# A change to a kernel

A Trainium2 kernel in raw Bass. Each change is traced through the code before it is run; then its result is given, and at the end why.

## The inputs

From the reference program:

~~~python
D_MODEL = 1024
BATCH = 1
SEQ = 512
DEPTH = 2
GRID_W = 64
CTX_LEN = 256
D_SSM = 512
D_FNET = 512
SSM_GROUP = 16
N_SSM_GROUPS = D_SSM // SSM_GROUP
STATE = 64
N_FNET_HEADS = 4
FNET_HEAD = D_FNET // N_FNET_HEADS
D_FF = 2816
N_MOD = 9
EPS = 1e-6
DT_MIN = 1e-3
DT_MAX = 1e-1
POS_BASE = 10000.0
kernel_name = "hybrid_s5_fnet_macaron_adaln_block"
_drawn_inputs = setup_inputs
def setup_inputs(seed: int = 0) -> dict:
    key = jax.random.key(seed)
    ks = jax.random.split(key, 24)
    f32 = jnp.float32
    D = D_MODEL
    G, P, H = N_SSM_GROUPS, STATE, SSM_GROUP
    nrm = lambda k, shape, s: jax.random.normal(k, shape, f32) * s
    n_idx = jnp.arange(P, dtype=f32)
    return {
        "x": nrm(ks[0], (BATCH, SEQ, D), 1.0),
        "c": nrm(ks[1], (BATCH, D), 1.0),
        "ctx": nrm(ks[2], (BATCH, CTX_LEN, D), 1.0),
        "c_ctx": nrm(ks[3], (D,), 1.0),
        "w_ada": nrm(ks[4], (DEPTH, D, N_MOD * D), 0.5 * D ** -0.5),
        "b_ada": nrm(ks[5], (DEPTH, N_MOD * D), 0.01),
        "norm_g": 1.0 + nrm(ks[6], (DEPTH, 6, D), 0.02),
        "ffn1_gu": nrm(ks[7], (DEPTH, D, 2 * D_FF), D ** -0.5),
        "ffn1_down": nrm(ks[8], (DEPTH, D_FF, D), D_FF ** -0.5),
        "ffn2_gu": nrm(ks[9], (DEPTH, D, 2 * D_FF), D ** -0.5),
        "ffn2_down": nrm(ks[10], (DEPTH, D_FF, D), D_FF ** -0.5),
        "w_in": nrm(ks[11], (DEPTH, D, D_SSM + D_FNET), D ** -0.5),
        "w_out": nrm(ks[12], (DEPTH, D_SSM + D_FNET, D), (D_SSM + D_FNET) ** -0.5),
        "ssm_lam_re": -0.5 + nrm(ks[13], (DEPTH, 2, G, P), 0.01),
        "ssm_lam_im": math.pi * n_idx + nrm(ks[14], (DEPTH, 2, G, P), 0.01),
        "ssm_log_dt": jax.random.uniform(ks[15], (DEPTH, 2, G), f32, math.log(DT_MIN), math.log(DT_MAX)),
        "ssm_b_re": nrm(ks[16], (DEPTH, 2, G, P, H), (2 * H) ** -0.5),
        "ssm_b_im": nrm(ks[17], (DEPTH, 2, G, P, H), (2 * H) ** -0.5),
        "ssm_c_re": nrm(ks[18], (DEPTH, 2, G, H, P), 2 ** -0.5),
        "ssm_c_im": nrm(ks[19], (DEPTH, 2, G, H, P), 2 ** -0.5),
        "ssm_d": nrm(ks[20], (DEPTH, D_SSM), 1.0),
        "w_glu": nrm(ks[21], (DEPTH, D_SSM, D_SSM), D_SSM ** -0.5),
        "w_fmix": nrm(ks[22], (DEPTH, N_FNET_HEADS, FNET_HEAD, FNET_HEAD), FNET_HEAD ** -0.5),
    }
def setup_inputs(seed=0):
    import zlib
    import numpy as np
    out = dict(_drawn_inputs(seed))
    spreads = {}
    factors = {'b_ada': 3.746, 'norm_g': 4.388, 'ssm_lam_re': 8.0}
    for name, (base, spread) in spreads.items():
        noise = np.random.default_rng([zlib.crc32(name.encode()), seed]).standard_normal(out[name].shape)
        drawn = base * np.exp(spread * noise) if base else spread * noise
        out[name] = __import__('jax').numpy.asarray(drawn.astype(out[name].dtype))
    for name, factor in factors.items():
        out[name] = (out[name] * factor).astype(out[name].dtype)
    return out
~~~

## The kernel

This version passes the check below. Parts that the changes do not touch are left out, as marked.

~~~python
import math
from contextlib import ExitStack
import numpy as np
import concourse.bass as bass
from concourse import mybir
DEPTH, D, SEQ, CTX = 2, 1024, 512, 256
TOK = SEQ + CTX
FF = 2816
KC = D // 128
FC = FF // 128
NMOD = 9
EPS = 1e-6
# ... lines 13 to 27 left out
RAW_SLOTS, SPLIT_SLOTS = 3, 3
# ... lines 29 to 40 left out
def build(nc, x, c, ctx_in, c_ctx, w_ada, b_ada, norm_g, ffn1_gu, ffn1_down, ffn2_gu, ffn2_down, w_in, w_out,
# ... lines 42 to 56 left out
    wH = sb("wH", [128, SPLIT_SLOTS, 1024], 88, f32r)
    wL = sb("wL", [128, SPLIT_SLOTS, 1024], 100, f32r)
# ... lines 59 to 147 left out
    ps = stack.enter_context(nc.psum_tensor("ps", [128, 8, 512], f32))
# ... lines 149 to 170 left out
    ada_first = [sem(f"ada_first{i}") for i in range(6)]
# ... lines 172 to 176 left out
    ada_turned = sem("ada_turned")
    ada_taken = sem("ada_taken")
# ... lines 179 to 291 left out
    def make_norm(layer, k, tok0, weight, S=None):
        N = Section("post", {})
        N.spill = S.spill if S else None
        N.layer, N.k, N.tok0, N.weight = layer, k, tok0, weight
        return N
    def make_pre(layer, k, tok0):
        N = Section("pre", {})
        N.layer, N.k, N.tok0, N.sq = layer, k, tok0, sq
        N.banks = (4, 5) if k == 1 else (6, 7)
# ... lines 301 to 327 left out
    pres = [pre_first] + [p[3] for p in plan[:-1]]
    for p, pre, N in zip(plan, pres, [None] + [p[2] for p in plan]):
# ... lines 330 to 332 left out
        pre.after = N
# ... lines 334 to 354 left out
    def split_hi(act, n):
        if n >= NU:
            return
        act.wait_ge(raw_ready[n % RAW_SLOTS], 16 * (n // RAW_SLOTS + 1))
        if n >= SPLIT_SLOTS:
            act.wait_ge(w_used, n - SPLIT_SLOTS + 1)
        nc.scalar.activation(wH[:, n % SPLIT_SLOTS, :], raw[:, n % RAW_SLOTS, :], ACT.Copy).then_inc(w_hi, 1)
    def split_lo(dve, n):
# ... lines 363 to 365 left out
        nc.vector.tensor_tensor(wL[:, n % SPLIT_SLOTS, :], raw[:, n % RAW_SLOTS, :],
                                wH[:, n % SPLIT_SLOTS, :].bitcast(f32), ALU.subtract).then_inc(w_lo, 1)
    def three(pairs, dst, first, last):
        n = 0
        for wh, wl, xh, xl in pairs:
            for a, b in ((wh, xh), (wh, xl), (wl, xh)):
                ins = nc.tensor.matmul(dst, a, b, start=first and n == 0, stop=last and n == 3 * len(pairs) - 1)
# ... lines 373 to 380 left out
    def wtile(n, cols=128):
        s = n % SPLIT_SLOTS
# ... lines 383 to 417 left out
    FIRST_RIDES = 8
# ... lines 419 to 432 left out
    def ada_steps(dve, R, first, last):
        before = STEPS * (R - FIRST_RIDES)
        w = adaW[:, R % 2]
        stt, ts_ = nc.vector.scalar_tensor_tensor, nc.vector.tensor_scalar
        for i in range(first, last):
# ... lines 438 to 441 left out
            if i == 0:
                dve.wait_ge(ada_ready[R % 2], 16 * ((R - FIRST_RIDES) // 2 + 1))
                ins = ts_(adaP[:], w[:, 0], siluC[:, 0, 0:1], None, ALU.mult)
            elif i == 1:
# ... lines 446 to 450 left out
        if last == STEPS:
            ada_block_sums(dve, R)
    def block_sums(R):
        at = 0 if R >= FIRST_RIDES + FFN_RIDES else 40 * RIDE
        return modraw[:, at:at + 8 * RIDE, :].rearrange("p a b -> p (a b)")[:, (R % 2) * 24:(R % 2) * 24 + 24]
    def fold(R):
        at = 8 * RIDE if R >= FIRST_RIDES + FFN_RIDES else 28 * RIDE
# ... lines 458 to 466 left out
    def ada_block_sums(dve, R):
        n = R - FIRST_RIDES
# ... lines 469 to 473 left out
    def ada_ride(pe, R, bank, col, between=None):
        pe.wait_ge(ada_first[R % 6], 16 * (R // 6 + 1))
# ... lines 476 to 494 left out
    def take_turned(act, R, bank, col):
        act.wait_ge(ada_turned, R + 1)
        nc.scalar.activation(modraw[:, R * RIDE:(R + 1) * RIDE, :],
                             ps[:, bank, col:col + 32 * RIDE].rearrange("p (a b) -> p a b", b=32)[:, :, 0:2], ACT.Copy)\
            .then_inc(ada_taken, 1)
    def ada_columns(pe, R, bank, col):
        pe.wait_ge(ada_sums, R - FIRST_RIDES + 1)
        pe.wait_ge(fold_made, 1 + R // (FIRST_RIDES + FFN_RIDES))
# ... lines 503 to 507 left out
    def take_columns(act, R, bank, col):
# ... lines 509 to 513 left out
        ins.then_inc(ada_taken, 1)
    def take_columns_late(dve, R, bank, col):
# ... lines 516 to 519 left out
        ins.then_inc(ada_taken, 1)
    def tile_slot(F, g):
        return g % F.slots
    def wait_tile(pe, F, g):
        if g < 4:
            pair, part = 0, g
        elif (g - 4) % 12 < 4 and g < 4 + 12 * (NPH - 1):
# ... lines 527 to 536 left out
    def ffn_tensor(pe, F, pre):
# ... lines 538 to 566 left out
        def last_down():
# ... lines 568 to 570 left out
            def part(m, wh, wl, s, first, last):
                for h, (t0, w) in enumerate(halves(F.tok0)):
                    ins = three([(wh[:, m, :], wl[:, m, :], midH[:, s, t0:t0 + w], midL[:, s, t0:t0 + w])],
                                ps[:, 2 * tile_slot(F, g + m) + h, 0:w], first, last)
# ... lines 575 to 587 left out
            for h, (t0, w) in enumerate(halves(F.tok0)):
                for m in (KC - 2, KC - 1):
# ... lines 590 to 596 left out
                    elif m == KC - 2:
# ... lines 598 to 621 left out
    def ffn_scalar(act, F, N):
# ... lines 623 to 629 left out
        def gate(i, g, f, ride):
# ... lines 631 to 638 left out
            split_hi(act, F.base + i + 3)
        def up(i, f):
            act.wait_ge(up_read, F.n0["up_read"] + f + 1)
            nc.scalar.activation(midH[:, f % 4, F.tok0:TOK], midF[:, f % 2, F.tok0:TOK], ACT.Copy).then_inc(mid_hi, 1)
            split_hi(act, F.base + i + 3)
# ... lines 644 to 646 left out
        for s in range(NPH - 1):
# ... lines 648 to 654 left out
            split_hi(act, F.base + 8 + 6 * s + 3)
            split_hi(act, F.base + 9 + 6 * s + 3)
# ... lines 657 to 664 left out
    def ffn_vector(dve, F):
        if F.ride0 == FIRST_RIDES + FFN_RIDES:
# ... lines 667 to 681 left out
        def down(i, g, p, ride=None, last=None):
            for m in range(KC):
# ... lines 684 to 691 left out
                if last is not None and m < 4:
                    ada_steps(dve, last, KC + 2 * m, KC + 2 * m + 2)
# ... lines 694 to 697 left out
                if last is not None and m == LAST_RIDE_CHUNK:
                    take_columns_late(dve, last, 2 * tile_slot(F, g + m), TOK // 2)
# ... lines 700 to 712 left out
        for s in range(NPH - 1):
# ... lines 714 to 716 left out
            for j in range(2):
# ... lines 718 to 720 left out
                elif j and last_ride(F, s) is not None:
# ... lines 722 to 748 left out
        sp.wait_ge(h_lo, KC * F.pre.nth + KC)
        for i, (bt, ct) in enumerate(((b_re, c_re), (b_im, c_im))):
            sp.dma_start(brow[:, i], bt[l].rearrange("d (q g) p h -> (g p) (d q) h", g=2)).then_inc(rows, 16)
            sp.dma_start(crow[:, i], ct[l].rearrange("d (q g) h p -> (g h) (d q) p", g=8)).then_inc(rows, 16)
    def gen_columns(pe, S):
        pe.wait_ge(rows, S.n0["rows"] + 16 * 4)
        idv = ident[:].rearrange("r (a g h) -> r g a h", a=QP, g=2)
        for i in range(2):
            for b in range(2 * HC):
                for g2 in range(2):
                    ins = nc.tensor.matmul(ps[g2 * NST:(g2 + 1) * NST, 6 + i, b * NST:(b + 1) * NST], crow[:, i, b, :],
                                           idv[:, g2], start=True, stop=True)
        ins.then_inc(ct_ps, 1)
    def gen_take_columns(act, S):
        act.wait_ge(ct_ps, S.n0["ct_ps"] + 1)
        nc.scalar.activation(CTr[:].rearrange("p t h -> p (t h)"), ps[:, 6, :], ACT.Copy)
        nc.scalar.activation(CTi[:].rearrange("p t h -> p (t h)"), ps[:, 7, :], ACT.Copy, scale=-1.0).then_inc(ct, 1)
    def gen_turn(pe, S, i):
        pe.wait_ge(v_made, S.n0["v_made"] + i + 1)
        if i:
            pe.wait_ge(strip_taken, S.n0["strip_taken"] + i)
        else:
            pe.wait_ge(ct, S.n0["ct"] + 1)
        for a in range(2):
            for t in range(QP):
                ins = nc.tensor.transpose(ps[:, 6 + a, t * 128:(t + 1) * 128], gV[:, a, t, :], ident[:])
        ins.then_inc(vt_ps, 1)
    def gen_take_turned(act, l, S, i):
        act.wait_ge(vt_ps, S.n0["vt_ps"] + i + 1)
        nc.scalar.activation(gVT[:].rearrange("p a t c -> p a (t c)"), ps[:, 6:8, :], ACT.Copy).then_inc(vt, 1)
        act.wait_ge(vt, S.n0["vt"] + i + 1)
        act.dma_start(piece_of(VT_d, l, i, 128), gVT[:]).then_inc(vt_store, 16)
    def gen_lags(pe, S, i):
        q, d = divmod(i, 2)
        pe.wait_ge(vt, S.n0["vt"] + i + 1)
        pe.wait_ge(w_made, S.n0["w_made"] + i + 1)
        def lag_term(c0, c1, a, dd, rhs, first, last):
            for p in range(QP):
                for g2 in range(2):
                    half = slice(g2 * NST, (g2 + 1) * NST)
                    ins = nc.tensor.matmul(ps[32 * p:32 * p + 32, 6 + g2, c0:c1], Bw[half, a, dd, p, :], rhs(half, a, dd, p),
                                           start=first, stop=last)
            return ins
        def ahead(half, a, dd, p):
            return gW[half, a, p, 0:112]
        def behind(half, a, dd, p):
            return gW[half, a, p, 16:128]
        def centre(half, a, dd, p):
            return (CTr, CTi)[a][half, dd * NPAIR + q * QP + p, :]
        if d == 0:
            lag_term(T8 * GH, STRIP, 0, 0, ahead, True, False)
            ins = lag_term(T8 * GH, STRIP, 1, 0, ahead, False, True)
        else:
            lag_term(0, 112, 0, 1, behind, True, False)
            lag_term(0, 112, 1, 1, behind, False, True)
            lag_term(112, 128, 0, 0, centre, True, False)
            lag_term(112, 128, 1, 0, centre, False, False)
            lag_term(112, 128, 0, 1, centre, False, False)
            ins = lag_term(112, 128, 1, 1, centre, False, True)
        ins.then_inc(tz_ps, 1)
    def gen_take_lags(act, S, i):
        q, d = divmod(i, 2)
        act.wait_ge(tz_ps, S.n0["tz_ps"] + i + 1)
        if d == 0 and q:
            act.wait_ge(strip_store, S.n0["strip_store"] + 16 * QP * q)
        cols = slice(0, T8 * GH) if d else slice(T8 * GH, STRIP)
        nc.scalar.activation(strip[:, :, cols], ps[:, 6:8, cols], ACT.Copy).then_inc(strip_taken, 1)
    def spill_x(pool, S, pre):
        if pre.after:
            wait_x(pool, pre.after, POOL_CHUNKS[-1])
            wait_x(pool, pre.after, DVE_CHUNKS[-1])
# ... lines 820 to 825 stand in the diff
    def reload_x(pool):
        pool.dma_start(xT[:].rearrange("p k t -> p (k t)"), x_d).then_inc(x_back, 16)
    def gen_pool(pool, F):
        l, S = F.layer, F.gen
        tt = nc.gpsimd.tensor_tensor
        spill_x(pool, F, F.pre)
        plink(pool, nc.gpsimd.memset(Bw[:], 0.0))
        def level(i):
            if i == 0:
                return P8R[:, l * LD:(l + 1) * LD], P8I[:, l * LD:(l + 1) * LD]
            t = piv_top if i == NPIV - 1 else piv_low[:, i - 1]
            return t[:, 0, :], t[:, 1, :]
        pool.wait_ge(rows, S.n0["rows"] + 16 * 4)
        fr, fi = (x[:, l * LD:(l + 1) * LD].unsqueeze(2).broadcast_to([128, LD, GH]) for x in (cfR, cfI))
        t1, t2 = (gt[:, i].rearrange("p a c -> p (a c)").rearrange("p (t h) -> p t h", h=GH) for i in range(2))
        for a, b, o, op in ((0, 1, BbR, ALU.subtract), (1, 0, BbI, ALU.add)):
            plink(pool, tt(t1, brow[:, a], fr, ALU.mult))
            plink(pool, tt(t2, brow[:, b], fi, ALU.mult))
            plink(pool, tt(o[:], t1, t2, op))
        def four(x, t0):
            return x[:, t0:t0 + QP, :].unsqueeze(2).broadcast_to([128, QP, T8, GH])
        def powers(t, k0, k1, t0):
            c0 = l * LD + t0
            v = t[:, k0:k1 + 1, c0:c0 + QP] if k1 > k0 else t[:, k0:(k1 - 1 if k1 else None):-1, c0:c0 + QP]
            return v.rearrange("p k t -> p t k").unsqueeze(3).broadcast_to([128, QP, T8, GH])
        def tiles(x, a):
            return x[:, a].rearrange("p t (k h) -> p t k h", h=GH)
        def spread(dst, x, k0, k1, t0, signs, done):
            xr, xi = four(x[0], t0), four(x[1], t0)
            pr, pi = powers(LkR, k0, k1, t0), powers(LkI, k0, k1, t0)
            for u, v, o, op in ((xr, xi, 0, signs[0]), (xi, xr, 1, signs[1])):
                plink(pool, tt(tiles(gt, 0), u, pr, ALU.mult))
                plink(pool, tt(tiles(gt, 1), v, pi, ALU.mult))
                ins = tt(tiles(dst, o), tiles(gt, 0), tiles(gt, 1), op)
                if o == 0:
                    plink(pool, ins)
            ins.then_inc(done, 1)
        def state_in(i):
            q, d = divmod(i, 2)
            if i:
                pool.wait_ge(vt_ps, S.n0["vt_ps"] + i)
                pool.wait_ge(vt_store, S.n0["vt_store"] + 16 * i)
            k0, k1 = ((T8 - 1, 0), (0, T8 - 1))[d]
            spread(gV, (BbR, BbI), k0, k1, d * NPAIR + q * QP, (ALU.subtract, ALU.add), v_made)
        def state_out(i):
            q, d = divmod(i, 2)
            if i:
                pool.wait_ge(tz_ps, S.n0["tz_ps"] + i)
                pool.wait_ge(w_store, S.n0["w_store"] + 16 * i)
            else:
                pool.wait_ge(ct, S.n0["ct"] + 1)
            pool.wait_ge(v_made, S.n0["v_made"] + i + 1)
            if d == 0:
                for a, b in ((0, BbR), (1, BbI)):
                    for dd in range(2):
                        t0 = dd * NPAIR + q * QP
                        plink(pool, nc.gpsimd.tensor_copy(Bw[:, a, dd, :, 0:GH], b[:, t0:t0 + QP, :]))
            k0, k1 = ((1, T8), (T8, 1))[d]
            spread(gW, (CTr, CTi), k0, k1, d * NPAIR + q * QP, (ALU.add, ALU.subtract), w_made)
            pool.wait_ge(w_made, S.n0["w_made"] + i + 1)
            pool.dma_start(piece_of(W_d, l, i, 128), gW[:]).then_inc(w_store, 16)
        def skip_lag(q):
            pool.wait_ge(strip_taken, S.n0["strip_taken"] + 2 * q + 2)
            pool.wait_ge(v_made, S.n0["v_made"] + min(2 * q + 3, PIECES))
            plink(pool, tt(dterm[:], mask[:].unsqueeze(1).broadcast_to([128, 2, GH]),
                           skipD[:, :, l, q].unsqueeze(2).broadcast_to([128, 2, GH]), ALU.mult))
            at = strip[:, :, 112:128]
            plink(pool, tt(at, at, dterm[:], ALU.add))
            for p in range(QP):
                pool.dma_start(strip_d[l, q].rearrange("h (g w) -> h g w", g=QG)[:, 2 * p:2 * p + 2, :],
                               strip[32 * p:32 * p + GH]).then_inc(strip_store, 16)
# ... lines 897 to 974 left out
    def row_sums(pe, bank, squares, t0, t1, first, last):
        blocks = squares.rearrange("p (b q i) -> p q b i", q=4, i=32)
        b0, b1 = t0 // 128, t1 // 128
        for q in range(4):
            ins = nc.tensor.matmul(ps[32 * q:32 * q + 32, bank, 32 * b0:32 * b1], ones[:, 0:1].broadcast_to([128, 32]),
                                   blocks[:, q, b0:b1, :], start=first, stop=last)
        return ins
    def columns(dve, bank, tok0, dst):
        b = tok0 // 128
        return nc.vector.tensor_reduce(dst[:, b:6], ps[:, bank, 32 * b:192].rearrange("p (b i) -> p b i", i=32),
                                       mybir.AxisListType.X, ALU.max, apply_transpose=True)
    def spread_matmuls(pe, bank_ctx, bank_lat, tok0, columns):
        for b in range(tok0 // 128, TOK // 128):
            bank, col = (bank_ctx, b * 128) if b < 2 else (bank_lat, b * 128 - CTX)
            ins = nc.tensor.matmul(ps[:, bank, col:col + 128], columns[:, b:b + 1].broadcast_to([128, 128]), ident[:],
                                   start=True, stop=True)
        return ins
    def keep_clock(pe, count):
        for _ in range(count):
            nc.tensor.matmul(ps[:, 1, 0:128], ident[:], ident[:], start=True, stop=True)
    def post_tensor(pe, N, S):
        pe.wait_ge(sq_y, KC * N.nth + 6)
        pe.wait_ge(sum_y, N.nth + 1)
        row_sums(pe, 0, sumY[:], N.tok0, TOK, True, False)
        if N.tok0 == 0:
            for m in (KC - 2, KC - 1):
                pe.wait_ge(sq_half, 2 * N.nth + m - (KC - 2) + 1)
                row_sums(pe, 0, sq[:, m, :], 0, HALF, False, False)
        for m in (KC - 2, KC - 1):
            pe.wait_ge(sq_y, KC * N.nth + m + 1)
            ins = row_sums(pe, 0, sq[:, m, :], N.tok0 or HALF, TOK, False, m == KC - 1)
        ins.then_inc(ss_y, 1)
        keep_clock(pe, 3)
        pe.wait_ge(rs_y, N.nth + 1)
        spread_matmuls(pe, 2, 3, N.tok0, rstd).then_inc(bc_y, 1)
        if S.tag.startswith("f1"):
            head_weights(pe, S.gen)
        else:
            keep_clock(pe, 10)
        wait_x(pe, N, 0)
        keep_clock(pe, 3)
    def pre_tensor(pe, N):
        for m in range(KC):
            pe.wait_ge(sq_x, KC * N.nth + m + 1)
            ins = row_sums(pe, N.banks[0], N.sq[:, m, :], N.tok0, TOK, m == 0, m == KC - 1)
        ins.then_inc(ss_x, 1)
        if N.after:
            keep_clock(pe, 3)
            pre_spread(pe, N)
            keep_clock(pe, 4)
            pe.wait_ge(h_tmp, KC * N.nth + 1)
            keep_clock(pe, 3)
            pe.wait_ge(h_hi, KC * N.nth + 1)
            keep_clock(pe, 2)
    def pre_spread(pe, N):
        pe.wait_ge(rs_x, N.nth + 1)
        spread_matmuls(pe, *N.banks, N.tok0, rstdX).then_inc(bc_x, 1)
    def root(act, at, tok0, nth, ready, done):
        b = tok0 // 128
        act.wait_ge(ready, nth + 1)
        nc.scalar.activation(at[:, b:6], at[:, b:6], ACT.Sqrt, bias=ones[:, 1:2], scale=1.0 / D).then_inc(done, 1)
    def square_y(act, N, S, m):
        y_ready(act, S, m)
        nc.scalar.activation(sq[:, m, N.tok0:TOK], yT[:, m, N.tok0:TOK], ACT.Square).then_inc(sq_y, 1)
    def square_last(act, N, S):
        for m in (KC - 2, KC - 1):
            act.wait_ge(half_read, 2 * N.nth + m - (KC - 2) + 1)
            nc.scalar.activation(sq[:, m, 0:HALF], yT[:, m, 0:HALF], ACT.Square).then_inc(sq_half, 1)
        for m in (KC - 2, KC - 1):
            y_ready(act, S, m)
            nc.scalar.activation(sq[:, m, HALF:TOK], yT[:, m, HALF:TOK], ACT.Square).then_inc(sq_y, 1)
    def post_scalar(act, N, S):
        root(act, rstd, N.tok0, N.nth, cols_y, sd_y)
        for n in S.late:
            split_hi(act, n)
    def square_x(act, N, wait_chunk):
# ... lines 1051 to 1058 stand in the diff
                if m == 0 and N.tok0 == 0:
                    if v == CTXV:
                        act.wait_ge(h_tmp_ctx, N.nth + 1)
                    else:
                        act.wait_ge(h_tmp, KC * N.nth + 1)
                ins = nc.scalar.activation(hH[:, m, t0:t1], tmpN[:, m % 2, t0:t1], ACT.Identity,
                                           bias=coefS[:, m, v:v + 1])
                if m == 0 and N.tok0 == 0 and v == CTXV:
                    ins.then_inc(h_hi_ctx, 1)
            ins.then_inc(h_hi, 1)
    def mod_chunk(layer, i):
        at = (layer * NMOD + i) * KC
        return modraw[:, at:at + KC, :], adaB[:, at:at + KC].unsqueeze(2).broadcast_to([128, KC, 2])
    def g_chunk(layer, i):
        at = (layer * 6 + i) * KC
        return gT[:, at:at + KC].unsqueeze(2).broadcast_to([128, KC, 2])
    def coef_post(dve, N):
        a, b = mod_chunk(N.layer, 3 * N.k + 2)
        dlink(dve, nc.vector.tensor_tensor(coefP[:], a, b, ALU.add))
        dsync(dve)
        dlink(dve, nc.vector.scalar_tensor_tensor(coefP[:], coefP[:], N.weight, g_chunk(N.layer, 2 * N.k + 1),
                                                  ALU.mult, ALU.mult))
    def coef_pre(dve, N):
        a, b = mod_chunk(N.layer, 3 * N.k + 1)
        dlink(dve, nc.vector.tensor_tensor(coefA[:], a, b, ALU.add))
        dsync(dve)
        dlink(dve, nc.vector.scalar_tensor_tensor(coefA[:], coefA[:], 1.0, g_chunk(N.layer, 2 * N.k), ALU.add, ALU.mult))
        a, b = mod_chunk(N.layer, 3 * N.k)
        dlink(dve, nc.vector.tensor_tensor(coefS[:], a, b, ALU.add))
    def post_vector(dve, N, S):
        dve.wait_ge(ss_y, N.nth + 1)
        columns(dve, 0, N.tok0, rstd).then_inc(cols_y, 1)
        b = N.tok0 // 128
        dve.wait_ge(sd_y, N.nth + 1)
        nc.vector.reciprocal(rstd[:, b:6], rstd[:, b:6]).then_inc(rs_y, 1)
        dve.wait_ge(bc_y, N.nth + 1)
        wait_back(dve, N)
        dsync(dve)
        for m in range(KC):
            if m >= 2:
                wait_x(dve, N, m - 2)
            for t0, t1, v in token_segments(N.tok0):
                ins = nc.vector.scalar_tensor_tensor(tmpN[:, m % 2, t0:t1], yT[:, m, t0:t1], coefP[:, m, v:v + 1],
                                                     seg_ps(2, 3, v), ALU.mult, ALU.mult)
            ins.then_inc(y_norm, 1)
            if m in DVE_CHUNKS:
                dve.wait_ge(y_norm, KC * N.nth + m + 1)
                add_to_x(dve, nc.vector, N, m, x_new)
        for n in S.late:
            split_lo(dve, n)
    def flip_rows(dve, N):
        dve.wait_ge(ss_x, N.nth + 1)
        columns(dve, N.banks[0], N.tok0, rstdX).then_inc(cols_x, 1)
    def inverse_x(dve, N):
        dve.wait_ge(sd_x, N.nth + 1)
        b = N.tok0 // 128
        nc.vector.reciprocal(rstdX[:, b:6], rstdX[:, b:6]).then_inc(rs_x, 1)
    def pre_vector(dve, N):
        dve.wait_ge(bc_x, N.nth + 1)
        dsync(dve)
        def scaled(m, t0, t1, v):
            return nc.vector.scalar_tensor_tensor(tmpN[:, m % 2, t0:t1], xT[:, m, t0:t1], coefA[:, m, v:v + 1],
                                                  seg_ps(*N.banks, v), ALU.mult, ALU.mult)
        def low(m, t0, t1, v):
            return nc.vector.scalar_tensor_tensor(hL[:, m, t0:t1], tmpN[:, m % 2, t0:t1], coefS[:, m, v:v + 1],
                                                  hH[:, m, t0:t1].bitcast(f32), ALU.add, ALU.subtract)
        def rest(m):
            dve.wait_ge(h_hi, KC * N.nth + m + 1)
            for t0, t1, v in token_segments(N.tok0):
                ins = low(m, t0, t1, v)
            ins.then_inc(h_lo, 1)
        first = 0
        if N.tok0 == 0:
# ... lines 1132 to 1140 left out
            first = 2
        for m in range(first, KC):
# ... lines 1143 to 1157 left out
    def mix_sync(sp, M, pre):
# ... lines 1159 to 1166 left out
        def load_units(first, last):
            for i in range(first, last):
# ... lines 1169 to 1269 left out
    def mix_tensor(pe, M, pre):
# ... lines 1271 to 1362 left out
        def fourier_half(m):
# ... lines 1364 to 1366 left out
            elif m < 4:
# ... lines 1368 to 1406 left out
        if not tok0:
            n = 17
            pe.wait_ge(w_lo, M.base + n + 1)
            for h in range(2):
                for m in (KC - 2, KC - 1):
# ... lines 1412 to 1416 left out
                    elif m == KC - 2:
                        ins.then_inc(os_ps, 1)
            ins.then_inc(w_used, 1)
    def wait_out(eng, M, i):
        if i < 6:
            eng.wait_ge(of_read, M.n0["of_read"] + i + 1)
        elif i < 10:
            eng.wait_ge(sig, M.n0["sig"] + i - 5)
        elif i < 12:
# ... lines 1426 to 1444 left out
    def mix_scalar(act, M, N):
# ... lines 1446 to 1450 left out
        def proj(m):
# ... lines 1452 to 1466 left out
            if m + 3 < 8:
                split_hi(act, M.base + m + 3)
# ... lines 1469 to 1520 left out
        for i in range(8, 11):
            split_hi(act, M.base + i)
# ... lines 1523 to 1527 left out
        def take_fourier(m):
# ... lines 1529 to 1534 left out
            if m % 2:
                split_hi(act, M.base + n + 3)
        def gate(m):
# ... lines 1538 to 1546 left out
            if m % 2:
                split_hi(act, M.base + n + 3)
# ... lines 1549 to 1570 left out
        for m in range(KC if tok0 else KC - 2):
            square_y(act, N, M, m)
            if m % 2 and m < KC - 1:
                split_hi(act, M.base + 17 + m // 2)
# ... lines 1575 to 1700 left out
        rows = "l d (q g) p -> (l d q) (g p)"
        sp.dma_start(prow[0:64, 0, :], lam_re.rearrange(rows, g=2)).then_inc(s_par, 16)
        sp.dma_start(prow[64:128, 0, :], lam_im.rearrange(rows, g=2)).then_inc(s_par, 16)
        sp.dma_start(prow[0:96, 1, :], norm_g.rearrange("l i (m p) -> (l i m) p", p=128)).then_inc(s_par, 16)
        for l in range(DEPTH):
            sp.dma_start(prow[0:72, 2 + l, :], b_ada[l].rearrange("(m p) -> m p", p=128)).then_inc(s_par, 16)
        sp.dma_start(prow[0:8, 4, :], c.rearrange("a (m p) -> (a m) p", p=128)).then_inc(s_par, 16)
        sp.dma_start(prow[8:16, 4, :], c_ctx.rearrange("(m p) -> m p", p=128)).then_inc(s_par, 16)
        sp.dma_start(prow[16:24, 4, :], ssm_d.rearrange("l (m p) -> (l m) p", p=128)).then_inc(s_par, 16)
        swapped = prow[24:32, 4, :].rearrange("r (p g h) -> r p g h", g=2, h=GH)
        dv = ssm_d.rearrange("l (q p g h) -> g (l q) p h", p=QP, g=2, h=GH)
        for g in range(2):
            sp.dma_start(swapped[:, :, g, :], dv[1 - g]).then_inc(s_par, 16)
        for h in range(2):
            sp.dma_start(pdt[64 * h:64 * h + 64, 0:2], log_dt.rearrange("l d (q g) -> (l d q) g", g=2)).then_inc(s_par, 16)
        sp.dma_start(posR[:], pos_row).then_inc(s_pos, 16)
        sp.dma_start(posC[:], pos_col).then_inc(s_pos, 16)
        sp.dma_start(xin[:, 0:2, :], ctx_in[0].rearrange("(b p) d -> p b d", p=128)).then_inc(s_xin, 16)
        sp.dma_start(xin[:, 2:6, :], x[0].rearrange("(b p) d -> p b d", p=128)).then_inc(s_xin, 16)
    def start_pool(pool):
        nc.gpsimd.memset(ident[:], 0.0).then_inc(s_id, 1)
        nc.gpsimd.memset(ones[:], 1.0).then_inc(s_id, 1)
        nc.gpsimd.memset(modrow[:], 0.0).then_inc(s_id, 1)
        pool.wait_ge(s_id, 3)
        nc.gpsimd.affine_select(out=ident[:], in_=ident[:], compare_op=ALU.not_equal, fill=1.0, base=0,
                                pattern=[[-1, 128]], channel_multiplier=1).then_inc(s_id, 1)
        nc.gpsimd.memset(ones[:, 1:2], EPS).then_inc(s_id, 1)
        pool.wait_ge(s_id, 5)
        plink(pool, nc.gpsimd.tensor_tensor(mask[:], ident[:, 0:GH], ident[:, 32:32 + GH], ALU.add))
        plink(pool, nc.gpsimd.tensor_tensor(mask[:], mask[:], ident[:, 64:64 + GH], ALU.add))
        plink(pool, nc.gpsimd.tensor_tensor(mask[:], mask[:], ident[:, 96:96 + GH], ALU.add))
        for R in range(FIRST_RIDES):
            if R == 2:
                pool.wait_ge(s_xin, 32)
            if R >= 6:
                pool.wait_ge(ada_used, R - 5)
            pool.dma_start(ada_early[R], ada_source(0, R)).then_inc(ada_first[R % 6], 16)
    def start_tensor(pe):
        pe.wait_ge(s_id, 5)
        pe.wait_ge(s_par, 16 * 12)
        pe.wait_ge(s_dt, 1)
        nc.tensor.transpose(ps[:, 6, 0:128], prow[:, 0, :], ident[:])
        nc.tensor.transpose(ps[:, 6, 128:256], prow[:, 5, :], ident[:])
        nc.tensor.transpose(ps[:, 6, 256:352], prow[0:96, 1, :], ident[0:96, 0:96])
        nc.tensor.transpose(ps[:, 6, 384:416], prow[0:32, 4, :], ident[0:32, 0:32])
        for l in range(DEPTH):
            ins = nc.tensor.transpose(ps[:, 7, 128 * l:128 * l + 72], prow[0:72, 2 + l, :], ident[0:72, 0:72])
        ins.then_inc(s_parps, 1)
        pe.wait_ge(s_xin, 32)
        for m in range(KC):
            if m >= 2:
                pe.wait_ge(s_xctx, m - 1)
                pe.wait_ge(s_xlat, m - 1)
            for b in range(6):
                bank, col = (2 * (m % 2), b * 128) if b < 2 else (2 * (m % 2) + 1, b * 128 - CTX)
                ins = nc.tensor.transpose(ps[:, bank, col:col + 128], xin[:, b, m * 128:(m + 1) * 128], ident[:])
            ins.then_inc(s_xps, 1)
        pe.wait_ge(s_xctx, KC)
        pe.wait_ge(s_xlat, KC)
        pe.wait_ge(s_silu, 2)
        pe.wait_ge(s_parT, 3)
        pe.wait_ge(s_lam, 1)
        pre_tensor(pe, pres[0])
        for R in range(FIRST_RIDES):
            if R == 2:
                pre_spread(pe, pres[0])
            if R >= 4:
                pe.wait_ge(ada_rows, R - 3)
            turn = lambda: ada_turn(pe, R - 1, 4 + (R - 1) % 2, 128 * ((R - 1) // 2))
            ada_ride(pe, R, R % 4, 0, turn if R == COEF_RIDES else None)
# ... lines 1771 to 1776 stand in the diff
        act.wait_ge(s_parps, 1)
        nc.scalar.activation(lamT[:].rearrange("p a c -> p (a c)"), ps[:, 6, 0:256], ACT.Copy).then_inc(s_lam, 1)
        nc.scalar.activation(gT[:], ps[:, 6, 256:352], ACT.Copy).then_inc(s_parT, 1)
        nc.scalar.activation(adaB[:].rearrange("p (l m) -> p l m", l=DEPTH),
                             ps[:, 7, 0:256].rearrange("p (l m) -> p l m", l=DEPTH)[:, :, 0:72], ACT.Copy).then_inc(s_parT, 1)
        nc.scalar.activation(skipD[:].rearrange("p g l q -> p (g l q)"), ps[:, 6, 400:416], ACT.Copy).then_inc(s_parT, 1)
        for v in range(2):
            nc.scalar.activation(siluC[:, :, v], ps[:, 6, 384 + 8 * v:392 + 8 * v], ACT.Silu).then_inc(s_silu, 1)
        act.wait_ge(s_lam, 1)
        nc.scalar.activation(lt[:, 0, :], lamT[:, 1, 0:64], ACT.Exp).then_inc(s_trig, 1)
        nc.scalar.activation(r8[:], lamT[:, 1, 0:64], ACT.Exp, scale=float(T8)).then_inc(s_trig, 1)
        act.wait_ge(s_red, 1)
        nc.scalar.activation(lt[:, 3, :], lt[:, 2, :], ACT.Sin).then_inc(s_trig, 1)
        nc.scalar.activation(lt[:, 4, :], lt[:, 2, :], ACT.Sin, scale=0.5).then_inc(s_trig, 1)
        for m in range(KC):
            act.wait_ge(s_xps, m + 1)
            nc.scalar.activation(xT[:, m, 0:CTX], ps[:, 2 * (m % 2), 0:CTX], ACT.Copy).then_inc(s_xctx, 1)
# ... lines 1794 to 1808 stand in the diff
        dve.wait_ge(s_exp, 1)
        tt(prow[:, 5, :].rearrange("p (g s) -> p g s", g=2), prow[:, 0, :].rearrange("p (g s) -> p g s", g=2),
           pdt[:, 2:4].unsqueeze(2).broadcast_to([128, 2, NST]), ALU.mult).then_inc(s_dt, 1)
        dve.wait_ge(s_lam, 1)
        ang = lamT[:, 1, 64:128]
        def d(ins):
            dlink(dve, ins)
            dsync(dve)
        d(ts_(lt[:, 1, :], ang, 1.0 / TWO_PI, MAGIC, ALU.mult, ALU.add))
        d(ts_(lt[:, 1, :], lt[:, 1, :], MAGIC, None, ALU.subtract))
        d(stt(lt[:, 2, :], lt[:, 1, :], -PI_A, ang, ALU.mult, ALU.add))
        d(stt(lt[:, 2, :], lt[:, 1, :], -PI_B, lt[:, 2, :], ALU.mult, ALU.add))
        d(stt(lt[:, 2, :], lt[:, 1, :], -PI_C, lt[:, 2, :], ALU.mult, ALU.add))
        ts_(lt[:, 2, :], lt[:, 2, :], 3.1415925, -3.1415925, ALU.min, ALU.max).then_inc(s_red, 1)
        dve.wait_ge(s_id, 5)
        make_fold(dve, FIRST_RIDES)
        for m in range(KC):
            dve.wait_ge(s_xps, m + 1)
            if m == 0:
                dve.wait_ge(s_pos, 32)
            rows = SEQ // GRID_W
            if m < 4:
                pos = posR[:, m, :].unsqueeze(2).broadcast_to([128, rows, GRID_W])
            else:
                pos = posC[:, m - 4, :].unsqueeze(1).broadcast_to([128, rows, GRID_W])
            tt(xT[:, m, CTX:TOK].rearrange("p (r c) -> p r c", c=GRID_W),
               ps[:, 2 * (m % 2) + 1, 0:SEQ].rearrange("p (r c) -> p r c", c=GRID_W), pos, ALU.add).then_inc(s_xlat, 1)
        dve.wait_ge(s_trig, 4)
        mag, sn, sh, cs = lt[:, 0, :], lt[:, 3, :], lt[:, 4, :], lt[:, 5, :]
        t0, t1, t2, t3 = (lt[:, 6 + i, :] for i in range(4))
        d(tt(t0, sh, sh, ALU.mult))
        d(ts_(cs, t0, -2.0, 1.0, ALU.mult, ALU.add))
        dlink(dve, nc.vector.memset(LkR[:, 0, :], 1.0))
        dlink(dve, nc.vector.memset(LkI[:, 0, :], 0.0))
        dlink(dve, tt(LkR[:, 1, :], mag, cs, ALU.mult))
        d(tt(LkI[:, 1, :], mag, sn, ALU.mult))
        def product(o_r, o_i, ar, ai, br, bi):
            dlink(dve, tt(t0, ar, br, ALU.mult))
            dlink(dve, tt(t1, ai, bi, ALU.mult))
            dlink(dve, tt(t2, ar, bi, ALU.mult))
            d(tt(t3, ai, br, ALU.mult))
            dlink(dve, tt(o_r, t0, t1, ALU.subtract))
            d(tt(o_i, t2, t3, ALU.add))
# ... lines 1852 to 1857 stand in the diff
        d(tt(t1, li, li, ALU.mult))
        d(tt(t0, t0, t1, ALU.add))
        d(nc.vector.reciprocal(lt[:, 11, :], t0))
        dlink(dve, ts_(lt[:, 12, :], li, -1.0, None, ALU.mult))
        dsync(dve)
        product(lt[:, 13, :], lt[:, 14, :], lt[:, 10, :], LkI[:, 1, :], lr, lt[:, 12, :])
        dlink(dve, tt(cfR[:], lt[:, 13, :], lt[:, 11, :], ALU.mult))
        dlink(dve, tt(cfI[:], lt[:, 14, :], lt[:, 11, :], ALU.mult))
        product(lt[:, 13, :], lt[:, 14, :], cs, sn, cs, sn)
        product(lt[:, 15, :], lt[:, 16, :], lt[:, 13, :], lt[:, 14, :], lt[:, 13, :], lt[:, 14, :])
        product(lt[:, 13, :], lt[:, 14, :], lt[:, 15, :], lt[:, 16, :], lt[:, 15, :], lt[:, 16, :])
        dlink(dve, tt(t0, lt[:, 13, :], lt[:, 13, :], ALU.mult))
        d(tt(t1, lt[:, 14, :], lt[:, 14, :], ALU.mult))
        d(tt(t0, t0, t1, ALU.add))
        d(ts_(t0, t0, -0.5, 1.5, ALU.mult, ALU.add))
# ... lines 1873 to 1880 stand in the diff
        dve.wait_ge(ada_taken, 2 * KC // RIDE + 1)
        coef_pre(dve, pres[0])
        pre_vector(dve, pres[0])
    def end_tensor(pe, N):
        wait_x(pe, N, POOL_CHUNKS[-1])
        wait_x(pe, N, DVE_CHUNKS[-1])
        for b in range(4):
            if b >= 2:
                pe.wait_ge(s_ocp, b - 1)
            for m in range(KC):
                bank = 4 + 2 * (b % 2) + m // 4
                ins = nc.tensor.transpose(ps[:, bank, (m % 4) * 128:(m % 4) * 128 + 128],
                                          xT[:, m, CTX + b * 128:CTX + (b + 1) * 128], ident[:])
            ins.then_inc(s_ops, 1)
    def end_scalar(act, N):
        for b in range(4):
            act.wait_ge(s_ops, b + 1)
            bank = 4 + 2 * (b % 2)
            nc.scalar.activation(ostage[:, b, :], ps[:, bank:bank + 2, :].rearrange("p b c -> p (b c)"), ACT.Copy)\
                .then_inc(s_ocp, 1)
    def end_sync(sp):
        for b in range(4):
            sp.wait_ge(s_ocp, b + 1)
            sp.dma_start(out[0, b * 128:(b + 1) * 128, :], ostage[:, b, :]).then_inc(s_out, 16)
        sp.wait_ge(s_out, 64)
    with stack:
        block = stack.enter_context(nc.Block())
        @block.sync
        def _(sp):
            start_sync(sp)
            for (kind, S, _, _), pre in zip(plan, pres):
                (ffn_sync if kind == "ffn" else lambda e, s: mix_sync(e, s, pre))(sp, S)
            end_sync(sp)
        @block.gpsimd
        def _(pool):
            start_pool(pool)
            for (kind, S, N, nxt), pre in zip(plan, pres):
                if kind == "mix":
                    mix_pool(pool, S, pre)
                elif S.gen:
                    gen_pool(pool, S)
                add_squares(pool, N)
                post_pool(pool, N)
        @block.tensor
        def _(pe):
            start_tensor(pe)
            for (kind, S, N, nxt), pre in zip(plan, pres):
                (ffn_tensor if kind == "ffn" else mix_tensor)(pe, S, pre)
                post_tensor(pe, N, S)
                if nxt:
                    pre_tensor(pe, nxt)
            end_tensor(pe, plan[-1][2])
# ... lines 1933 to 1939 stand in the diff
                if nxt:
                    square_x(act, nxt, lambda m: wait_x(act, N, m))
                    root(act, rstdX, nxt.tok0, nxt.nth, cols_x, sd_x)
                    add_shift(act, nxt)
            end_scalar(act, plan[-1][2])
        @block.vector
        def _(dve):
            start_vector(dve)
            for (kind, S, N, nxt), pre in zip(plan, pres):
                if kind == "ffn":
                    ffn_vector(dve, S)
                else:
                    mix_vector(dve, S, pre)
                post_vector(dve, N, S)
                if nxt:
                    flip_rows(dve, nxt)
                    inverse_x(dve, nxt)
                    pre_vector(dve, nxt)
_INS = ['x', 'c', 'ctx', 'c_ctx', 'w_ada', 'b_ada', 'norm_g', 'ffn1_gu', 'ffn1_down', 'ffn2_gu', 'ffn2_down',
        'w_in', 'w_out', 'ssm_lam_re', 'ssm_lam_im', 'ssm_log_dt', 'ssm_b_re', 'ssm_b_im', 'ssm_c_re', 'ssm_c_im',
        'ssm_d', 'w_glu', 'w_fmix']
def shape_tables():
    quarter = D // 4
    omega = (np.float32(1.0) / (np.float32(10000.0) ** (np.arange(quarter, dtype=np.float32) / np.float32(quarter))))
    omega = omega.astype(np.float32)
    def code(n):
        ang = (np.arange(n, dtype=np.float32)[:, None] * omega[None, :]).astype(np.float32)
        enc = np.concatenate([np.sin(ang), np.cos(ang)], axis=-1).astype(np.float32)
        return np.ascontiguousarray(enc.T.reshape(4, 128, n).transpose(1, 0, 2))
    def dft(n):
        a = np.outer(np.arange(n), np.arange(n)) % n * (2 * np.pi / n)
        return np.cos(a) / np.sqrt(n), np.sin(a) / np.sqrt(n)
    def rows(m):
        n = m.shape[0]
        return m.reshape(n // 128, 128, n).transpose(1, 0, 2)
    cl, sl = dft(SEQ)
    cc, sc = dft(CTX)
    ch, sh = dft(128)
    lat = np.stack([rows(cl), rows(-sl)])
    cx = np.stack([rows(cc), rows(-sc)], axis=1)
    hd = np.stack([ch, sh], axis=1)
    return {"pos_row": code(SEQ // GRID_W), "pos_col": code(GRID_W), "dft_lat": lat, "dft_ctx": cx, "dft_head": hd}
def kernel(**inputs):
    import concourse.bacc as bacc
    from concourse.bass_utils import run_bass_kernel_spmd
    nc = bacc.Bacc("TRN2", target_bir_lowering=False, num_devices=1)
    arrays, args = {}, []
    tables = {k: np.ascontiguousarray(v, dtype=np.float32) for k, v in shape_tables().items()}
    for name in _INS + list(tables):
        a = np.ascontiguousarray(inputs[name]) if name in _INS else tables[name]
        arrays[f"in_{name}_dram"] = a
        args.append(nc.dram_tensor(f"in_{name}_dram", a.shape, mybir.dt.from_np(a.dtype), kind="ExternalInput").ap())
    args.append(nc.dram_tensor("out_0_dram", (1, SEQ, D), f32, kind="ExternalOutput").ap())
    build(nc, *args)
    r = run_bass_kernel_spmd(nc, [arrays], core_ids=[0])
    return r.results[0]["out_0_dram"]
~~~

## The check

Each version is built for the chip and then run in the instruction-level simulator with its race detector on. The run must end, and the outputs must be finite and agree with the reference within bounds. A version can fail by a data race, a semaphore race, a deadlock, NaN or inf, wrong values, a read of memory that it has not written, or a refusal by the build. The simulator fills memory that was never written with NaN and refuses most reads of bytes that still belong to an earlier tile.

## Change 1, to the kernel above

~~~diff
--- before.py
+++ after.py
@@ -820,6 +820,7 @@
         else:
             pool.wait_ge(s_xctx, KC)
             pool.wait_ge(s_xlat, KC)
+            pool.wait_ge(ada_first[(FIRST_RIDES - 1) % 6], 32)
         pool.dma_start(x_d, xT[:].rearrange("p k t -> p (k t)")).then_inc(x_spill, 16)
         pool.wait_ge(x_spill, 16 * S.spill)
         pool.wait_ge(h_lo, KC * pre.nth + KC)
@@ -1051,8 +1052,8 @@
         for m in range(KC):
             wait_chunk(m)
             nc.scalar.activation(N.sq[:, m, N.tok0:TOK], xT[:, m, N.tok0:TOK], ACT.Square).then_inc(sq_x, 1)
-    def add_shift(act, N):
-        for m in range(KC):
+    def add_shift(act, N, first=0, last=KC):
+        for m in range(first, last):
             if m or N.tok0:
                 act.wait_ge(h_tmp, KC * N.nth + m + 1)
             for t0, t1, v in token_segments(N.tok0):
@@ -1771,6 +1772,7 @@
             if R and R != COEF_RIDES:
                 turn()
         ada_turn(pe, FIRST_RIDES - 1, 4 + (FIRST_RIDES - 1) % 2, 128 * ((FIRST_RIDES - 1) // 2))
+        pe.wait_ge(ada_taken, FIRST_RIDES)
     def start_scalar(act):
         act.wait_ge(s_par, 16 * 12)
         nc.scalar.activation(pdt[:, 2:4], pdt[:, 0:2], ACT.Exp).then_inc(s_exp, 1)
@@ -1794,15 +1796,17 @@
         act.wait_ge(s_xctx, KC)
         square_x(act, pres[0], lambda m: act.wait_ge(s_xlat, m + 1))
         root(act, rstdX, pres[0].tok0, pres[0].nth, cols_x, sd_x)
-        for n in range(SPLIT_SLOTS):
-            split_hi(act, n)
         for R in range(FIRST_RIDES):
+            if R == FIRST_RIDES - 1:
+                add_shift(act, pres[0], 0, 1)
             if R != COEF_RIDES:
                 take_rows(act, R, R % 4, 0)
             if R:
                 take_turned(act, R - 1, 4 + (R - 1) % 2, 128 * ((R - 1) // 2))
             if R == COEF_RIDES:
                 take_rows(act, R, R % 4, 0)
+            if R < SPLIT_SLOTS:
+                split_hi(act, R)
         take_turned(act, FIRST_RIDES - 1, 4 + (FIRST_RIDES - 1) % 2, 128 * ((FIRST_RIDES - 1) // 2))
     def start_vector(dve):
         tt, ts_, stt = nc.vector.tensor_tensor, nc.vector.tensor_scalar, nc.vector.scalar_tensor_tensor
@@ -1852,6 +1856,10 @@
         for k in range(2, T8 + 1):
             a, b = (k + 1) // 2, k // 2
             product(LkR[:, k, :], LkI[:, k, :], LkR[:, a, :], LkI[:, a, :], LkR[:, b, :], LkI[:, b, :])
+            if k == 5:
+                flip_rows(dve, pres[0])
+            elif k == 6:
+                inverse_x(dve, pres[0])
         lr, li = lamT[:, 0, 0:64], lamT[:, 0, 64:128]
         d(ts_(lt[:, 10, :], LkR[:, 1, :], -1.0, None, ALU.add))
         dlink(dve, tt(t0, lr, lr, ALU.mult))
@@ -1873,8 +1881,6 @@
         dlink(dve, tt(P8R[:], lt[:, 13, :], t0, ALU.mult))
         dlink(dve, tt(P8I[:], lt[:, 14, :], t0, ALU.mult))
         dsync(dve)
-        flip_rows(dve, pres[0])
-        inverse_x(dve, pres[0])
         for n in range(SPLIT_SLOTS):
             split_lo(dve, n)
         dve.wait_ge(s_parT, 3)
@@ -1933,7 +1939,7 @@
         @block.scalar
         def _(act):
             start_scalar(act)
-            add_shift(act, pres[0])
+            add_shift(act, pres[0], 1)
             for kind, S, N, nxt in plan:
                 (ffn_scalar if kind == "ffn" else mix_scalar)(act, S, N)
                 post_scalar(act, N, S)
~~~

### Trace

1. Hunks in order.
 - `spill_x`, first-section branch: Pool gains `wait_ge(ada_first[1], 32)`, since (8-1) % 6 = 1.
 - `add_shift` takes `first, last`. It touches hH, tmpN, coefS, h_tmp, h_tmp_ctx, h_hi and h_hi_ctx.
 - `start_tensor`: PE gains `wait_ge(ada_taken, 8)` at its end.
 - `start_scalar`: the three `split_hi` calls move from before the ride loop to the ends of iterations R = 0, 1, 2. `add_shift(act, pres[0], 0, 1)` enters at R = 7.
 - `start_vector`: `flip_rows` and `inverse_x` move up to k = 5 and k = 6 of the power loop. They touch bank 6, rstdX, ss_x, cols_x, sd_x and rs_x.
 - The same pair is deleted before `split_lo`.
 - Scalar block: `add_shift(act, pres[0], 1)`.

2. Pool wait. `start_pool` issues R = 0..7, each `.then_inc(ada_first[R % 6], 16)`. Semaphore 1 receives 16 from R = 1 and 16 from R = 7, so 32 is reachable. Could DMA 7 be held for ever? It is issued after `pool.wait_ge(ada_used, 2)`, earlier on the same queue, and depends only on PE's early rides. Both increments are needed for 32, so a mix of the two cannot satisfy the wait early. The wait only delays the store to `x_d`.

3. `add_shift` ranges. The call with (0, 1) does m = 0, and the call with first = 1 does m = 1..7. Together they give 8 increments of h_hi in the same order as before, so thresholds `KC * N.nth + m + 1` keep their meaning. Later sections use the defaults 0 and KC.

4. PE wait. ada_taken receives one increment per `take_turned`, R = 0..7, which makes 8. Later increments come from `take_columns` and `take_columns_late`, for rides from 8 on. Their matmuls are in sections that PE enters after this wait, so those cannot fill the count of 8. Why it matters: h_hi = 1 used to imply that every ACT read of banks 0..5 was over, and with chunk 0 early it no longer does. `take_rows(7)` precedes `take_turned(7)` on ACT, and ScalarE is strict FIFO. `take_turned(7)` signals on completion, so the wait restores that cover for the ffn matmuls.

5. `split_hi` move. Units 0, 1, 2 wait only for raw_ready, since n < 3 = SPLIT_SLOTS. R runs through 0, 1, 2, so w_hi still counts 1, 2, 3 in order. DVE's `split_lo` comes after the power tables and needs w_hi. ACT reaches `split_hi(2)` after `take_rows(2)` and `take_turned(1)`. Those need PE rides up to 2 and turn 1, and PE at R = 2 runs `pre_spread`, which needs rs_x. Does rs_x wait for `split_lo`? No: `inverse_x` stands before `split_lo` in the new order, as in the old. The chain is acyclic.

6. Moved DVE pair. T8*GH is 128 by the `tiles` views and slices 112 = 7*16, so T8 = 8 and the loop k = 2..8 meets both 5 and 6. `flip_rows` waits ss_x >= 1 from `pre_tensor`. That needs s_xlat 8 (DVE, already issued), s_xctx 8, s_silu, s_parT, s_lam and sq_x 8. ACT supplies its part without further DVE tables: its s_red wait is met before the DVE copy loop, and s_trig 4 precedes the power loop. At k = 6 `inverse_x` waits sd_x. ACT's `root` waits cols_x, incremented at k = 5, and stands directly after `square_x`. Deadlock is excluded here.

7. Operands of the moved pair. `columns` reads bank 6 (pres[0].banks = (6, 7) unless k is 1, and the first pre is an ffn's). The previous writer is `row_sums`, closed by ss_x. Earlier readers of bank 6 on ACT were finished through s_lam, s_parT 3 and s_silu 2. PE writes the bank again only in `pre_spread`, after rs_x. rstdX goes DVE, cols_x, ACT, sd_x, DVE, rs_x, PE: each hop has a semaphore. Neighbouring `product` calls use lt and Lk, not rstdX, and each ends in `d(...)`, which syncs. Nothing in the deleted place used the pair's waits for lt.

8. ACT at R = 7: `add_shift` chunk 0 waits h_tmp_ctx >= 1, then h_tmp >= 1. DVE first needs `ada_taken >= 2*KC/RIDE + 1`. The 24-column ride block of `8 * RIDE` gives RIDE = 3, so 16 // 3 + 1 = 6. Before R = 7 ACT has issued `take_turned` for R - 1 = 0..5, exactly 6. Chunks 0..17 are then present, and coef_pre reads 0..15. Had the call stood at R = 5, this would be a cycle; at 7 it is not.

9. The other DVE needs: s_parT 3, w_hi 3 (given at R = 2), and bc_x (PE at R = 2). The branch for tok0 = 0, lines 1132 to 1140, is left out; chunk 0's two scaled writes are expected there. Could it need h_hi of chunk 1 before chunk 0's h_tmp? The printed `rest(m)` pattern and the old ACT order (chunk 0 first) make that no change from before: ACT still serves chunk 0 before chunk 1.

10. Does PE need anything from ACT's iteration 7 first? Ride 7 waits ada_rows 4. Turn 6 needs the rows of ride 6, and `take_rows(6)` is issued in iteration 6, even if that is COEF_RIDES. Ride 7 therefore proceeds while ACT stands in `add_shift`, and only turn 7 follows ACT's later rows.

11. Data of early chunk 0. coefS is written before `dsync(dve)` in `pre_vector`, whose later h_tmp increments release ACT. tmpN slot 0 is reused only for m = 2, after chunk 0's h_hi. coef_pre reads modraw 0..15, while `take_turned(6)` writes 18..20, which is disjoint.

12. Aliasing. hH[:, 0] and then hL[:, 0] are now written before rides 6 and 7 are known to be finished, where all eight were finished before. Do `ada_early[6]` and `ada_early[7]`, or slots still being read, cover hH, hL or modrow? The allocation lines and the ada_early list are left out, so this stays open. ACT has seen ride 5's turn complete, so slots of rides 0..5 are already read. Only where 6 and 7 sit matters. DVE was already writing tmpN at this time in the passing version.

13. Other users of h_hi, h_lo as "start is over": full h_lo = 8 still needs ACT's chunks 1..7 after the loop, so Pool's `h_lo` wait in `spill_x` is as strong as before. PE is covered by step 4. Most of Sync's ffn waits are not printed.

14. Weighing: no cycle or unordered access follows from the printed lines. The riskiest new access is chunk 0's write of hH during rides 6 and 7, whose placement is unseen. The banks' side of the early h_hi is closed by `pe.wait_ge(ada_taken, FIRST_RIDES)`. The forecast is a pass, with a data race on aliased SBUF as the main alternative.

Verdict before the run: it passes the check (chance of passing: 77 in 100).

### Result

The version passed the check. It also gave the right result on a Trainium2 chip.

## Why change 1 passed

A near version failed with a data race:

~~~text
PsumBankConflict: PSUM bank conflict (core 0): PE WRITE(ps) and the earlier Activation READ(ps) both use PSUM bank 4, partitions 0-31, and nothing orders them: the earlier instruction is Activation instruction #64 and engine PE is only synchronized with Activation instructions through #63.
Prior Instruction I-19988 : ACT Activation wait:S[ada_turned]>=7 out=[dt.float32@modraw_55_set+36:[[288, 128], [1, 6]]] in=[dt.float32@ps_set+2432:[[4096, 128], [32, 3], [1, 2]], 0, 1, 0] func=ActivationFunctionType.Copy  update:S[ada_taken]++1
[cut]
~~~

From that version to this one:

~~~diff
--- before.py
+++ after.py
@@ -1773,4 +1773,5 @@
                 turn()
         ada_turn(pe, FIRST_RIDES - 1, 4 + (FIRST_RIDES - 1) % 2, 128 * ((FIRST_RIDES - 1) // 2))
+        pe.wait_ge(ada_taken, FIRST_RIDES)
     def start_scalar(act):
         act.wait_ge(s_par, 16 * 12)
~~~

The easiest place to break was PSUM bank 4. Before the change, all of `add_shift` followed `take_turned(7)` on the ScalarE queue, so a PE wait on chunk 0's `h_lo`, which DVE raises behind `h_hi`, also covered every earlier ScalarE read of `ps`. Now chunk 0 is done at `R == FIRST_RIDES - 1`, ahead of `take_rows(7)`, `take_turned(6)` and `take_turned(7)`.

The near version lacks only `pe.wait_ge(ada_taken, FIRST_RIDES)`. Its message names the ScalarE read with `S[ada_turned]>=7`, input `ps_set+2432` and output `modraw_55_set+36`. Since 4*512 + 384 = 2432 and 6*3*2 = 36, this is `take_turned` of ride 6. It is ScalarE instruction #64, and PE was ordered only through #63. The PE write is not named; it is likely an early matmul of the first ffn section.

With the wait, the eighth `ada_taken` increment comes from `take_turned(7)`, behind #64. ScalarE is strict FIFO, and no column ride can have supplied a count yet, because its matmuls come later on PE. That ordering follows from the code and the Trainium skill's page on TensorE. The bank rule is in the message, and the skill's PSUM page states it for the chip, by bank and quadrant.

The trace in hindsight. The forecast was right. Step 4 decided it: it saw what `h_hi` used to imply and that eight `ada_taken` increments restore it.

Step 12 is false in "before rides 6 and 7 are known to be finished", and step 14 repeats it with "during rides 6 and 7". `take_rows(6)` is issued in iteration 6, ahead of chunk 0, so only ride 7 is open, given that `take_rows` waits for its ride; its body is left out.

Steps 9 and 12 rested on left-out lines, and step 13 left most of the Sync waits unseen. The pass settles the aliasing and early-write doubts for the checker; the chip run shows only a right result.

To carry over. When part of a ScalarE block is moved ahead of PSUM reads, list which later PE writes relied on its semaphore to cover those reads, and check that another wait counts the last of them.
